# A change to a kernel

A Trainium2 kernel in raw Bass. Each change is traced through the code before it is run; then its result is given, and at the end why.

## The inputs

From the reference program:

~~~python
D_MODEL = 1024
BATCH = 1
SEQ = 256
DEPTH = 2
DEC_BATCH = 8
DEC_SEQ = 1
PAST_LEN = 256
PAGE_SIZE = 128
D_MIX = D_MODEL
HEAD_DIM = 64
GROUP_W = D_MIX // 4
C_A = GROUP_W
CONV_A_W = 31
H_B = GROUP_W // HEAD_DIM
DV_B = HEAD_DIM
DK_B = HEAD_DIM // 2
GLA_RANK = 16
GLA_TAU = 16.0
GLA_CHUNK = 64
C_C = GROUP_W
CONV_C_W = 3
H_D = GROUP_W // HEAD_DIM
DH_D = HEAD_DIM
Q_BLOCK = 128
FORGET_BIAS_INIT = 3.0
D_FF = ((8 * D_MODEL // 3 + 127) // 128) * 128
EPS = 1e-6
NEG_INF = -1e30
OFF_A = 0
N_A = 2 * C_A
OFF_B = OFF_A + N_A
N_B = 2 * H_B * DK_B + 2 * H_B * DV_B + GLA_RANK
OFF_C = OFF_B + N_B
N_C = 3 * C_C
OFF_D = OFF_C + N_C
N_D = 3 * H_D * DH_D + H_D
N_IN = OFF_D + N_D
kernel_name = 'hymba_style_conformer_gla_shortconv_fox_decoder_step'
F32 = jnp.float32
~~~

The reference program's inputs, by name, type and shape:

~~~text
x_prompt: float32 [1, 256, 1024]
x_sample: float32 [8, 1, 1024]
state_conv_a: float32 [2, 8, 30, 256]
state_gla: float32 [2, 8, 4, 32, 64]
state_conv_c: float32 [2, 8, 2, 256]
cache_k: float32 [2, 20, 128, 4, 64]
cache_v: float32 [2, 20, 128, 4, 64]
cache_logf: float32 [2, 20, 128, 4]
page_table: int32 [8, 2]
ffn1_pre_g: float32 [2, 1024]
ffn1_post_g: float32 [2, 1024]
ffn1_w_gate: float32 [2, 1024, 2816]
ffn1_w_up: float32 [2, 1024, 2816]
ffn1_w_down: float32 [2, 2816, 1024]
mix_pre_g: float32 [2, 1024]
mix_post_g: float32 [2, 1024]
w_in: float32 [2, 1024, 2836]
w_out: float32 [2, 1024, 1024]
a_conv_w: float32 [2, 31, 256]
a_conv_b: float32 [2, 256]
a_ln_g: float32 [2, 256]
a_ln_b: float32 [2, 256]
b_gate_w2: float32 [2, 16, 128]
b_gate_b: float32 [2, 128]
b_out_norm_g: float32 [2, 256]
c_conv_w: float32 [2, 3, 256]
d_forget_b: float32 [2, 4]
ffn2_pre_g: float32 [2, 1024]
ffn2_post_g: float32 [2, 1024]
ffn2_w_gate: float32 [2, 1024, 2816]
ffn2_w_up: float32 [2, 1024, 2816]
ffn2_w_down: float32 [2, 2816, 1024]
~~~

## The kernel

This version passes the check below. Parts that the changes do not touch are left out, as marked.

~~~python
from contextlib import ExitStack
import concourse.bass as bass
from concourse import mybir
F32 = mybir.dt.float32
F32R = mybir.dt.float32r
I32 = mybir.dt.int32
ALU = mybir.AluOpType
ACT = mybir.ActivationFunctionType
AX = mybir.AxisListType
P = 128
L = 2
D = 1024
TP, TD = 256, 8
NT = TP + TD
KD = D // P
FF = 2816
KF = FF // P
NPOOL, PAGE, NPAGES = 20, 128, 2
EPS = 1e-6
LN_HALF = -0.6931471805599453
TAPS_A, TAPS_C = 31, 3
H = 4
DK, DV, CH = 32, 64, 64
GLA_TAU = 16.0
COLS = KD * P
ALR, FG, BQ, BK, AV, AG, BG, BV, DQ, DKK, DVV, CB, CC, CX = 0, 1, 2, 3, 4, 6, 8, 10, 12, 14, 16, 18, 19, 20
# ... lines 27 to 43 left out
for _n, _w in (("ident", 128), ("ones", TP), ("blk", 128), ("tri", 3 * P), ("lvm", 7 * CH), ("rst", TP),
               ("hv", H * DV), ("hvt", 2 * P), ("sel", H * P), ("heads", 2 * P), ("dec", TD)):
# ... lines 46 to 49 left out
YB, YC, YD, YA = 0, 2, 4, 6
# ... lines 51 to 56 left out
INIT = {"split_done": RING, "unit_done": RING, "gu_read": 4, "y_scaled": 2, "silu_ready": 2, "act_ready": 2, "act_lo": 2,
        "hg_hi": 8, "h_sq": 8, "h_acc": 9, "hg_ready": 8, "y_acc": 1, "y_sum": 1, "stored": 1}
def decoder_kernel(nc, ins, outs, per, tally):
    with ExitStack() as ctx:
        def sb(name, shape, dt=F32, scope=ctx):
            return scope.enter_context(nc.sbuf_tensor(name, shape, dt))
# ... lines 63 to 78 left out
        y_acc = sb("y_acc", [P, NT])
        h_acc = sb("h_acc", [P, NT])
# ... lines 81 to 83 left out
        with ExitStack() as scope:
            act_hi = sb("act_hi", [P, KF, NT], F32R, scope)
            act_lo = sb("act_lo", [P, KF, NT], F32R, scope)
            gate_s = sb("gate_s", [P, 2, NT], F32, scope)
            up_s = sb("up_s", [P, 2, NT], F32, scope)
            silu_s = sb("silu_s", [P, 2, NT], F32, scope)
            act_s = sb("act_s", [P, 2, NT], F32, scope)
        proj = sb("proj", [P, 24, NT])
        ym_hi = sb("ym_hi", [P, KD, NT], F32R)
        ym_lo = sb("ym_lo", [P, KD, NT], F32R)
        lv = sb("lv", [P, 6, TP])
        lvf = lv[:, :, :].rearrange("p a b -> p (a b)")
        o_sq = lvf[:, 0:2 * NT].rearrange("p (a b) -> p a b", a=2)
# ... lines 97 to 106 stand in the diff
        a_prod = smT_flat[:, 0:2 * TD * TAPS_A].rearrange("p (c b t) -> p c b t", c=2, b=TD)
        lft = ln_t[0:H, :]
        vtok = sb("vtok", [P, 2, TP])
        kdt = sb("kdt", [P, 2, P])
        state = sb("state", [P, H, H * DV])
        v_diag = state[:, :, :].rearrange("p a (b v) -> p (a b) v", v=DV)
        st_tmp = sb("st_tmp", [P, TD, DV])
# ... lines 114 to 127 left out
        st = sb("st", [P, TD, DV])
        lfp = sb("lfp", [H * TD, TP])
        lfn = sb("lfn", [H * TD, 1])
        pages = sb("pages", [P, 16, TP])
        table = sb("table", [1, TD * NPAGES], I32)
        z_pad = lvf[:, 2 * NT:2 * NT + 2 * (TP + 2)].rearrange("p (a b) -> p a b", a=2)
        a_part, a_term = (y_acc, h_acc), (rs_y, ln_t)
        la, bc = z_t[:, 0, :], z_t[:, 1, :]
        soft, eb = h_sq[:, 0, :], h_sq[:, 1, :]
# ... lines 137 to 144 stand in the diff
        landed = [ctx.enter_context(nc.semaphore(f"landed{i}")) for i in range(RING)]
        x_in = [ctx.enter_context(nc.semaphore(f"x_in{k}")) for k in range(KD)]
        setup = ctx.enter_context(nc.semaphore("setup"))
        started = ctx.enter_context(nc.semaphore("started"))
        def sig(name, times=1, n=1):
            tally[name] = tally.get(name, 0) + n * times
            return S[name], n
# ... lines 152 to 154 left out
        def const(name, cols, part=P):
            return con[0:part, CON[name]:CON[name] + cols]
        ident, ones, blk = const("ident", P), const("ones", P), const("blk", P)
# ... lines 158 to 189 left out
        def round_unit(eng, lead, reps):
# ... lines 191 to 193 left out
            eng.activation(w_hi[:, slot, 0:w], raw[:, slot, 0:w], ACT.Copy).then_inc(*sig("hi_ready", reps))
# ... lines 195 to 201 left out
        def multiply_unit(eng, out, slot, x_hi, x_lo, tiles, k0, first, last, reps, ready=None):
            for k in range(tiles):
# ... lines 204 to 208 left out
                mm = eng.matmul(out, a_lo, x_hi[:, k0 + k, :], start=False, stop=(last and k == tiles - 1))
            mm.then_inc(*sig("unit_done", reps))
        def unit_bank(n):
            return ub[n if n < 4 else n % 2]
        def multiply_first(eng, l, phase, x_hi, x_lo, banks, widths, ready, count):
            for k in range(KD):
                for s in range(GROUP):
# ... lines 216 to 224 left out
                    mm = eng.matmul(out, a_lo, x_hi[:, k, :], start=False, stop=k == KD - 1)
                    if k == KD - 1:
                        mm.then_inc(*sig("unit_done"))
        block = ctx.enter_context(nc.Block())
        @block.sync
        def _(sp):
# ... lines 231 to 241 left out
            def load_past(l, s):
                def load(dst, src):
                    sp.dma_start(dst, ins[src][bass.ds(l, 1)].rearrange("a p c -> p (a c)")).then_inc(*sig("past", n=16))
                if s < TD * NPAGES:
# ... lines 246 to 251 left out
                    sp.dma_start(pages[:, s, :], ins["cache_k"][bass.ds(page, 1)].rearrange("a p c -> p (a c)"))\
                      .then_inc(*sig("keys_in", n=16))
# ... lines 254 to 268 left out
            def store_states(l, part):
# ... lines 270 to 279 left out
                if part == 2:
                    sp.wait_ge(*at(l, "b_S", 3))
# ... lines 282 to 320 left out
        def _(pe):
            def feed_forward(l, q):
                f = q // 2
                gu, dn = f"gu{f}", f"dn{f}"
                def gate_up(i, s, reps):
# ... lines 326 to 328 left out
                    multiply_unit(pe, ub[s][:, 0:NT], s, hg_hi, hg_lo, KD, 0, True, True, reps)
                pe.wait_ge(*at(l, "gu_read", f * 44))
                multiply_first(pe, l, gu, hg_hi, hg_lo, ub, [P] * GROUP, "hg_ready", 8 * (q - 1))
                pe.wait_ge(setup, 16 * 3)
                pe.wait_ge(*at(l, "h_acc", 9 * q))
                pe.matmul(NORM, ones, h_acc[:, :], start=True, stop=True).then_inc(*sig("h_sum"))
# ... lines 335 to 339 left out
                def down(i, s, reps):
# ... lines 341 to 344 left out
                    multiply_unit(pe, ub[s // 3 % 2][:, 0:NT], s % RING, act_hi, act_lo, DN_TILES[part], 8 * part,
                                  part == 0, part == 2, reps,
                                  ready=(lambda k: pe.wait_ge(*at(l, "act_lo", f * 22 + k + 1))) if s < 3 and reps == 1 else None)
# ... lines 348 to 352 left out
            def output_norm(l, q):
                pe.wait_ge(*at(l, "y_acc", 8 * q + 8))
                pe.matmul(NORM, ones, y_acc[:, :], start=True, stop=False)
# ... lines 356 to 358 left out
            def keep_warm(times):
                for _ in range(times):
                    pe.matmul(mb[0][:, 0:TP], ones, const("ones", TP), start=True, stop=True)
            def after(l, **counts):
                pe.wait_ge(setup, 16 * 3)
                for name, k in counts.items():
                    pe.wait_ge(*at(l, name, k))
            def rows(i):
# ... lines 367 to 382 stand in the diff
                    for j in range(2):
                        mm = pe.transpose(bank[:, (2 * g + j) * P:(2 * g + j + 1) * P], src[:, j, g * P:(g + 1) * P], ident)
# ... lines 385 to 399 stand in the diff
                    mm = pe.matmul(ub[2 + c % 2][:, (c // 2) * TP:(c // 2 + 1) * TP], kdt[rows(c % 2), c // 2, :], vtok[rows(c % 2), c // 2, :],
# ... lines 401 to 408 stand in the diff
                        if c:
                            pe.matmul(out, state[:, c - 1, j * P:(j + 1) * P], qe[:, c * CH:(c + 1) * CH], start=True, stop=False)
                        for i in range(2):
                            h = 2 * j + i
                            mm = pe.matmul(out[rows(i), :], vtok[rows(c % 2), c // 2, h * DV:(h + 1) * DV],
                                           scores[rows(c % 2), (c // 2 * H + h) * CH:(c // 2 * H + h + 1) * CH], start=c == 0, stop=True)
                mm.then_inc(*sig("b_o"))
                after(l, b_prod=1)
                for b in range(TD):
                    for i in range(2):
                        mm = pe.matmul(mb[2][rows(i), 2 * b:2 * b + 2], st_tmp[:, b, :], const("hv", H * DV)[:, i * DV::2 * DV], start=True, stop=True)
                mm.then_inc(*sig("b_od"))
            def gla_norm(l):
                after(l, b_osq=1, d_sm=2)
                for j in range(2):
                    mm = pe.matmul(mb[j][:, 0:NT], blk, o_sq[:, j, :], start=True, stop=True)
                mm.then_inc(*sig("b_gn"))
            def conv_sum(l):
                after(l, a_all=2, a_db=1, d_sm=4)
                for c in range(2):
                    mm = pe.matmul(ub[2][:, 0:NT], ones, ymix[:, YA + c, :], start=c == 0, stop=c == 1)
                mm.then_inc(*sig("a_sum"))
            def conv_var(l):
                after(l, a_sq=1)
                for c in range(2):
                    mm = pe.matmul(ub[3][:, 0:NT], ones, a_sqr[:, c, :], start=c == 0, stop=c == 1)
                mm.then_inc(*sig("a_var"))
            def fox_scores(l, h):
                after(l, d_qm=2, d_cf=2, proj=16, b_og=3)
                for out, q0, n in ((fox_bank[h][:, 0:P], 0, P), (fox_bank[h][:, P:3 * P], P, TP)):
                    pe.matmul(out, qm[:, h, q0:q0 + P], proj[:, DKK + h // 2, 0:n], start=True, stop=False)
                    mm = pe.matmul(out, const("sel", H * P, H)[:, h * P:(h + 1) * P], cf[:, 0:n], start=False, stop=True)
                mm.then_inc(*sig("d_sc"))
            def fox_transposes(l, h):
# ... lines 443 to 445 left out
                for i in range(3):
                    mm = pe.transpose(mb[h % 2][:, i * P:(i + 1) * P], sm[:, h, i * P:(i + 1) * P], ident)
                mm.then_inc(*sig("d_pT"))
            def fox_outputs(l):
                after(l, d_pt=4, d_vt=1)
                for h in range(H):
                    out = mb[2][rows(h % 2), h // 2 * TP:(h // 2 + 1) * TP]
                    pe.matmul(out, vtok[:, 0, h * DV:(h + 1) * DV], smT[:, h, 0:TP], start=True, stop=False)
                    mm = pe.matmul(out[:, P:TP], vtok[:, 1, h * DV:(h + 1) * DV], smT[:, h, TP:3 * P], start=False, stop=True)
                mm.then_inc(*sig("d_o"))
            def decode_scores(l, group):
                after(l, d_qm=2, keys_in=256)
                out = mb[3][:, 0:64].rearrange("p (g h b) -> p g h b", g=NPAGES, h=H)
                for b in range(4):
                    for j in range(2):
                        for g in range(NPAGES):
                            mm = pe.matmul(out[:, g, 2 * j:2 * j + 2, 4 * group + b], pages[:, (4 * group + b) * NPAGES + g, j * P:(j + 1) * P],
                                           qm[:, 2 * j:2 * j + 2, TP + 4 * group + b], start=True, stop=True)
                mm.then_inc(*sig("d_dsc"))
            def decode_new(l):
                after(l, d_pm=2, d_scs=1)
                pe.matmul(mb[3][0:32, 320:321], pm[:, :, :].rearrange("p h b -> p (h b)"), ones[:, 0:1], start=True, stop=True)\
                  .then_inc(*sig("d_new"))
            def decode_transposes(l):
                after(l, d_scs=1)
                for g in range(NPAGES):
                    mm = pe.transpose(mb[3][0:32, 64 + g * P:64 + (g + 1) * P], sct[:, 32 * g:32 * (g + 1)], ident)
                mm.then_inc(*sig("d_dT"))
            def decode_back(l):
                after(l, d_dp=2)
                for g in range(NPAGES):
                    pe.transpose(mb[3][:, 384 + 32 * g:384 + 32 * (g + 1)], sd[:, g * PAGE:(g + 1) * PAGE], ident[0:32, 0:32])
                for j in range(2):
                    mm = pe.matmul(mb[3][:, 480 + TD * j:480 + TD * (j + 1)], const("heads", 2 * P, 32)[:, j * P:(j + 1) * P], p_new[:, :],
                                   start=True, stop=True)
                mm.then_inc(*sig("d_dpT"))
            def decode_outputs(l, sequences):
                after(l, d_ptd=1, **{"values_in0" if sequences[-1] < 4 else "values_in1": 128})
                for b in sequences:
                    for j in range(2):
                        col = 448 + (j * TD + b) * 2
                        for g in range(NPAGES):
                            mm = pe.matmul(mb[3][:, col:col + 2], pages[:, b * NPAGES + g, j * P:(j + 1) * P],
                                           ptd[:, g, 2 * j:2 * j + 2, b], start=g == 0, stop=g == 1)
                mm.then_inc(*sig("d_dpv"))
            def mix(l, n):
                if n == 4:
                    after(l, proj=1)
                    pe.matmul(mb[2][:, 0:NT], par[0:16, PAR["wa2"]:PAR["wa2"] + P], proj[0:16, ALR, :], start=True, stop=True).then_inc(*sig("b_z"))
# ... lines 495 to 529 left out
            def mixer(l):
                multiply_first(pe, l, "in", hg_hi, hg_lo, ub, IN_WIDTH, "hg_ready", 0)
                pe.wait_ge(*at(l, "h_acc", 9))
                pe.matmul(NORM, ones, h_acc[:, :], start=True, stop=True).then_inc(*sig("h_sum"))
# ... lines 534 to 553 left out
        def _(act):
            def input_tile(l, q, k, gain):
                act.activation(hg_hi[:, k, :], resid[:, k, :], ACT.Copy, scale=gain[:, k:k + 1]).then_inc(*sig("hg_hi"))
                if k >= 2:
                    act.wait_ge(*at(l, "h_acc", 9 * q + k))
                act.activation(h_sq[:, k % 2, :], resid[:, k, :], ACT.Square).then_inc(*sig("h_sq"))
            def output_tile(l, q, n, bank, b, reps):
                act.wait_ge(*at(l, "y_acc", 8 * q + n))
# ... lines 562 to 580 left out
            def feed_forward(l, q):
# ... lines 582 to 596 left out
                def round_act(j, b, reps):
                    act.wait_ge(*at(l, "act_ready", f * 22 + j + 1))
                    act.activation(tile_of(act_hi, j), act_s[:, b, :], ACT.Copy).then_inc(*sig("act_hi", reps))
# ... lines 600 to 602 left out
                def down(i, s, reps, lead):
                    round_unit(act, lead, reps)
                    if s % 3 == 2:
                        n, b = i * 4 + s // 3, s // 3 % 2
                        act.wait_ge(S["unit_done"], l * UNITS + PHASES[dn][0] + i * 12 + s + 1 + RING)
                        output_tile(l, q, n, ub[b], b, reps)
                steps(act, dn, l, down, 12)
                boundary(l, q)
            def after(l, **counts):
                for name, k in counts.items():
                    act.wait_ge(*at(l, name, k))
            def rows(i):
                return slice(CH * i, CH * (i + 1))
# ... lines 616 to 621 left out
            def level_decays(l, i):
                after(l, b_D=2 * i if i < 7 else 13)
                if i >= 3:
                    after(l, b_kt=i - 2, b_qbl=i - 2)
                act.activation(lv[:, 2 + i % 2, :], lv[:, i % 2, :], ACT.Exp, scale=1 / GLA_TAU).then_inc(*sig("b_E"))
            def mix(l, n):
                if n == 5:
                    after(l, b_z=1)
                    softplus(l, soft[:, :], mb[2][:, 0:NT], par[:, PAR["ba"]:PAR["ba"] + 1], "b_sp")
# ... lines 631 to 633 left out
                if n == 4:
                    after(l, proj=3)
                    act.activation(proj[:, BQ, :], proj[:, BQ, :], ACT.Copy, scale=DK ** -0.5).then_inc(*sig("b_qs"))
                if n == 6:
                    after(l, b_bc=2)
                    act.activation(eb[:, :], bc[:, :], ACT.Exp, scale=1 / GLA_TAU).then_inc(*sig("b_eb"))
# ... lines 640 to 642 left out
                if n == 10:
                    act.preload_act_table(ACT.Sigmoid)
                    after(l, proj=10)
                    act.activation(proj[:, AG:AG + 2, :], proj[:, AG:AG + 2, :], ACT.Sigmoid).then_inc(*sig("a_sg"))
                    act.activation(sg[:, :, :], proj[:, BG:BG + 2, :], ACT.Sigmoid).then_inc(*sig("b_sg"))
# ... lines 648 to 656 stand in the diff
                        act.activation(qm[rows(i), i::2, :], proj[rows(i), DQ:DQ + 2, :], ACT.Copy).then_inc(*sig("d_qm"))
                if n == 16:
                    after(l, d_dsc=2)
                    act.activation(sct[:, :], mb[3][:, 0:64], ACT.Copy).then_inc(*sig("d_scs"))
                if n == 17:
                    after(l, b_o=1)
                    o = ymix[:, YB:YB + 2, 0:TP].rearrange("p j (g c t) -> p j g c t", g=2, c=2)
                    for c in range(2):
                        act.activation(o[:, :, :, c, :].rearrange("p j g t -> p g j t"), mb[c][:, 0:TP].rearrange("p (g j t) -> p g j t", g=2, j=2),
                                       ACT.Copy).then_inc(*sig("b_og"))
                    after(l, b_od=1)
                    act.activation(ymix[:, YB:YB + 2, TP:NT], mb[2][:, 0:16].rearrange("p (b j) -> p j b", j=2), ACT.Copy).then_inc(*sig("b_og"))
# ... lines 669 to 671 left out
                if n == 20:
                    after(l, d_vT=1)
                    act.activation(vtok[:, :, :].rearrange("p a b -> p (a b)"), mb[2][:, :], ACT.Copy).then_inc(*sig("d_vt"))
# ... lines 675 to 677 left out
                if n == 21:
                    after(l, d_dpT=1)
                    act.activation(ptd[:, :, :, :].rearrange("p g h b -> p (g h b)"), mb[3][:, 384:448], ACT.Copy).then_inc(*sig("d_ptd"))
                    after(l, b_gn=1)
                    for j in range(2):
                        act.activation(o_rs[:, j, :], mb[j][:, 0:NT], ACT.Ln, bias=biases[:, 0:1], scale=1.0 / DV).then_inc(*sig("b_rs"))
# ... lines 684 to 687 left out
                    for h in range(H):
                        for b, part in ((0, slice(0, P)), (1, slice(P, 3 * P))):
# ... lines 690 to 697 left out
                if n == 23:
                    after(l, a_var=1)
                    act.activation(a_rs[:, :], ub[3][:, 0:NT], ACT.Ln, bias=biases[:, 0:1], scale=1.0 / 256).then_inc(*sig("a_rsd"))
# ... lines 701 to 704 left out
                    act.activation(ymix[:, YD:YD + 2, 0:TP], mb[2][:, :].rearrange("p (a b) -> p a b", a=2), ACT.Copy).then_inc(*sig("d_y"))
# ... lines 706 to 709 left out
            def round_mixed(l, first):
                after(l, **{YB: dict(b_y=1), YA: dict(a_y=2), YD: dict(d_y=1, d_dy=2), YC: dict(c_y=1, c_y1=1)}[first])
                for k in (first, first + 1):
                    act.activation(ym_hi[:, k, :], ymix[:, k, :], ACT.Copy).then_inc(*sig("ym_hi"))
            def probabilities(l, h):
                after(l, d_pT=h + 1)
                act.activation(smT[:, h, :], mb[h % 2][:, 0:3 * P], ACT.Copy).then_inc(*sig("d_pt"))
# ... lines 717 to 735 left out
            for k in range(KD):
# ... lines 737 to 739 left out
                act.activation(hg_hi[:, k, :], resid[:, k, :], ACT.Copy, scale=gain0[:, k:k + 1]).then_inc(S["hg_hi"], 1)
                if k >= 2:
                    act.wait_ge(S["h_acc"], k)
# ... lines 743 to 749 left out
        def _(dve):
# ... lines 751 to 754 left out
            def boundary(l, q):
                dve.wait_ge(*at(l, "ry_ready", 2 * q + 2))
                for k in range(KD + 2):
# ... lines 758 to 762 left out
                    if 1 <= k <= KD:
                        dve.wait_ge(*at(l, "z_ready", 8 * q + k))
                        dve.tensor_tensor(resid[:, k - 1, :], resid[:, k - 1, :], z_t[:, (k - 1) % 2, :], ALU.add)\
# ... lines 766 to 768 left out
            def feed_forward(l, q):
                f = q // 2
                gu, dn = f"gu{f}", f"dn{f}"
                def gate_up(i, s, reps, lead):
# ... lines 773 to 776 left out
                    if s % 2:
                        dve.wait_ge(S["unit_done"], l * UNITS + PHASES[gu][0] + i * 4 + s + RING)
                        dve.wait_ge(*at(l, "silu_ready", f * 22 + j - 1))
                        dve.tensor_tensor(gate_s[:, b, :], ub[s - 1][:, 0:NT], rs_h[:, :], ALU.mult)\
                           .then_inc(*sig("gu_read", reps))
                        dve.wait_ge(S["unit_done"], l * UNITS + PHASES[gu][0] + i * 4 + s + 1 + RING)
                        dve.wait_ge(*at(l, "act_ready", f * 22 + j - 1))
                        dve.tensor_tensor(up_s[:, b, :], ub[s][:, 0:NT], rs_h[:, :], ALU.mult)\
# ... lines 785 to 788 left out
            def after(l, **counts):
                for name, k in counts.items():
                    dve.wait_ge(*at(l, name, k))
            def log_sigmoid(l, out, x, bias, minus, name):
                dve.tensor_scalar(out, x, bias, 0.0, ALU.add, ALU.min).then_inc(*sig(name))
                after(l, **{name: 1})
                dve.tensor_tensor(out, out, minus, ALU.subtract).then_inc(*sig(name))
            def level_exponents(l, i):
                if i >= 3:
                    after(l, b_E=i - 2)
                out = lv[:, i % 2, :]
                if i == 7:
                    b, out = (t.rearrange("p (n m) -> p n m", m=CH) for t in (bc[:, 0:TP], out))
                    dve.tensor_tensor(out, b[:, :, CH - 1:CH].to_broadcast([P, TP // CH, CH]), b, ALU.subtract).then_inc(*sig("b_D"))
                    return
                m = LEVELS[i]
                b, out = (t.rearrange("p (n two m) -> p n two m", two=2, m=m) for t in (bc[:, 0:TP], out))
                mid = b[:, :, 0, m - 1:m].to_broadcast([P, TP // (2 * m), m])
                dve.tensor_tensor(out[:, :, 0, :], mid, b[:, :, 0, :], ALU.subtract).then_inc(*sig("b_D"))
                dve.tensor_tensor(out[:, :, 1, :], b[:, :, 1, :], mid, ALU.subtract).then_inc(*sig("b_D"))
            def level_keys(l, i):
                after(l, b_E=i, proj=4)
                if i >= 3:
                    after(l, b_sc=i - 1)
# ... lines 813 to 826 stand in the diff
                        k = 2 * t + c
                        y, x, w = ymix[:, YA + c, 0:TP], a_pad[:, c, t:t + TP], par[:, PAR["acw"] + c * TAPS_A + t:PAR["acw"] + c * TAPS_A + t + 1]
                        if t == 0:
                            dve.tensor_scalar(y, x, w, par[:, PAR["acb"] + c:PAR["acb"] + c + 1], ALU.mult, ALU.add).then_inc(*sig("a_tap"))
                        else:
                            after(l, a_tap=k - 1)
                            dve.scalar_tensor_tensor(y, x, w, y, ALU.mult, ALU.add).then_inc(*sig("a_tap"))
            def mix(l, n):
                if n == 5:
                    after(l, b_z=1, b_sp=3)
                    log_sigmoid(l, la[:, :], mb[2][:, 0:NT], par[:, PAR["ba"]:PAR["ba"] + 1], soft[:, :], "b_la")
                    after(l, b_la=2)
                    dve.tensor_tensor_scan(bc[:, 0:TP], const("rst", TP), la[:, 0:TP], 0.0, ALU.mult, ALU.add).then_inc(*sig("b_bc"))
# ... lines 840 to 843 left out
                if n == 8:
# ... lines 845 to 847 left out
                    dve.tensor_tensor_scan(cf[:, 0:TP], const("ones", TP, H), lf[:, 0:TP], 0.0, ALU.mult, ALU.add).then_inc(*sig("d_cf"))
# ... lines 849 to 858 left out
                if n == 15:
                    after(l, b_kv=1, b_vb=1)
                    for c in range(2):
                        dve.tensor_tensor(state[:, c::2, :], ub[2 + c][:, :].rearrange("p (g v) -> p g v", g=2),
                                          const("hv", H * DV).unsqueeze(1).to_broadcast([P, 2, H * DV]), ALU.mult).then_inc(*sig("b_kvm"))
                    after(l, b_kvm=2)
                    for c in range(1, 4):
                        if c > 1:
# ... lines 867 to 873 stand in the diff
                    dve.tensor_tensor(st_tmp[:, :, :], st[:, :, :], proj[:, BQ, TP:NT].unsqueeze(2).to_broadcast([P, TD, DV]), ALU.mult)\
                       .then_inc(*sig("b_prod"))
                if n == 16:
                    after(l, past=PAST, lfn_in=16)
                    dve.tensor_tensor_scan(tail[:, :], const("ones", TP, H * TD), lfp[:, :], 0.0, ALU.mult, ALU.add).then_inc(*sig("d_ct"))
                    after(l, d_ct=1)
                    dve.tensor_tensor(dstat[:, 0:1], tail[:, TP - 1:TP], lfn[:, :], ALU.add).then_inc(*sig("d_ct"))
                    after(l, d_ct=2)
                    dve.tensor_scalar(tail[:, :], tail[:, :], -1.0, dstat[:, 0:1], ALU.mult, ALU.add).then_inc(*sig("d_ct"))
                if n == 18:
                    after(l, a_dp=2)
                    dve.tensor_reduce(ymix[:, YA:YA + 2, TP:NT], a_prod[:, :, :, :], AX.X, ALU.add).then_inc(*sig("a_dr"))
                    after(l, a_dr=1)
                    dve.tensor_tensor(ymix[:, YA:YA + 2, TP:NT], ymix[:, YA:YA + 2, TP:NT],
                                      par[:, PAR["acb"]:PAR["acb"] + 2].unsqueeze(2).to_broadcast([P, 2, TD]), ALU.add).then_inc(*sig("a_db"))
# ... lines 889 to 895 left out
                if n == 18:
                    after(l, d_dT=1, d_new=1, d_ct=3)
                    dve.scalar_tensor_tensor(sd[:, 0:TP], mb[3][0:H * TD, 64:64 + TP], DV ** -0.5, tail[:, :], ALU.mult, ALU.add).then_inc(*sig("d_ds"))
                    dve.tensor_scalar(sd[:, TP:TP + 1], mb[3][0:H * TD, 320:321], DV ** -0.5, None, ALU.mult).then_inc(*sig("d_ds"))
                    after(l, d_ds=2)
                    dve.tensor_reduce(dstat[:, 1:2], sd[:, :], AX.X, ALU.max, negate=True).then_inc(*sig("d_dmx"))
                if n == 19:
# ... lines 903 to 907 left out
                    dve.tensor_scalar(p_new[:, :], const("dec", TD, H * TD), sd[:, TP:TP + 1], None, ALU.mult).then_inc(*sig("d_dp"))
                if n in TAPS:
                    conv_taps(l, *TAPS[n])
                if n == 20:
                    after(l, a_tap=2 * A_DVE, a_ptap=2 * (TAPS_A - A_DVE))
                    for c in range(2):
                        dve.tensor_tensor(ymix[:, YA + c, 0:TP], ymix[:, YA + c, 0:TP], a_part[c][:, 0:TP], ALU.add).then_inc(*sig("a_all"))
                if n == 21:
# ... lines 916 to 924 left out
                    for b, part in ((0, slice(0, P)), (1, slice(P, 3 * P))):
                        dve.tensor_tensor(sm[:, :, part], sm[:, :, part],
                                          stats[:, 2, b * H:(b + 1) * H].unsqueeze(2).to_broadcast([P, H, P * (b + 1)]), ALU.mult).then_inc(*sig("d_pn"))
                if n == 22:
                    rest_mixed(l, YB)
                    after(l, a_sum=1)
                    for c in range(2):
                        dve.scalar_tensor_tensor(ymix[:, YA + c, :], ub[2][:, 0:NT], -1.0 / 256, ymix[:, YA + c, :], ALU.mult, ALU.add)\
                           .then_inc(*sig("a_cen"))
                if n == 24:
                    after(l, a_rsd=2)
                    dve.tensor_tensor(ymix[:, YA:YA + 2, :], ymix[:, YA:YA + 2, :], a_rs[:, :].unsqueeze(1).to_broadcast([P, 2, NT]), ALU.mult)\
# ... lines 937 to 944 left out
                    for t in range(TAPS_C):
                        for y_t, z_t1 in ((y[:, 0:TP], z[:, t:t + TP]), (y[:, TP:NT], z_dec[:, 1, :, t])):
                            if t == 0:
                                dve.tensor_scalar(y_t, z_t1, w[t], None, ALU.mult).then_inc(*sig("c_t1"))
                            else:
                                dve.scalar_tensor_tensor(y_t, z_t1, w[t], y_t, ALU.mult, ALU.add).then_inc(*sig("c_t1"))
# ... lines 951 to 953 left out
                    dve.tensor_tensor(d_tmp[:, :].rearrange("p (j b) -> p j b", j=2), mb[3][:, 480:496].rearrange("p (j b) -> p j b", j=2),
                                      proj[:, DVV:DVV + 2, TP:NT], ALU.mult).then_inc(*sig("d_dt"))
                    after(l, d_dt=1)
                    for i in range(2):
                        r = slice(CH * i, CH * (i + 1))
                        dve.tensor_tensor(ymix[r, YD:YD + 2, TP:NT], mb[3][r, 448 + i:480:2].rearrange("p (j b) -> p j b", j=2),
                                          d_tmp[r, :].rearrange("p (j b) -> p j b", j=2), ALU.add).then_inc(*sig("d_dy"))
# ... lines 961 to 965 left out
            def biased(l, h):
                after(l, d_sc=h + 1)
                dve.scalar_tensor_tensor(sm[:, h, :], fox_bank[h][:, 0:3 * P], DV ** -0.5, const("tri", 3 * P), ALU.mult, ALU.add).then_inc(*sig("d_sm"))
            def mixer(l):
                def evacuate(n):
                    m = IN_WIDTH[n]
                    dve.wait_ge(S["unit_done"], l * UNITS + PHASES["in"][0] + n + 1 + RING)
                    dve.tensor_tensor(proj[0:m, n, :], unit_bank(n)[0:m, 0:NT], rs_h[0:m, :], ALU.mult).then_inc(*sig("proj"))
                def inp(i, s, reps, lead):
                    rest_unit(dve, lead, reps)
                    if s == 1:
                        dve.wait_ge(*at(l, "rh_ready", 4))
                    if s >= 1:
                        evacuate(s - 1)
                    mix(l, s)
                steps(dve, "in", l, inp, 24)
                evacuate(23)
                mix(l, 24)
                for first in range(2, KD, 2):
                    rest_mixed(l, first)
# ... lines 986 to 1005 left out
        def _(pool):
            def output_squares(l, q):
                pool.wait_ge(*at(l, "y_sum", q))
                pool.tensor_tensor(y_acc[:, :], con[:, 0:NT], con[:, 0:NT], ALU.subtract).then_inc(*sig("y_acc"))
                for n in range(KD - 1):
                    pool.wait_ge(*at(l, "y_sq", 8 * q + n + 1))
                    pool.wait_ge(*at(l, "y_acc", 8 * q + n + 1))
                    pool.tensor_tensor(y_acc[:, :], y_acc[:, :], y_sq[:, n % 2, :], ALU.add).then_inc(*sig("y_acc"))
            def input_squares(l, q):
                pool.wait_ge(*at(l, "h_sum", q + 1))
                pool.tensor_tensor(h_acc[:, :], con[:, 0:NT], con[:, 0:NT], ALU.subtract).then_inc(*sig("h_acc"))
                for k in range(KD):
                    pool.wait_ge(*at(l, "h_sq", 8 * q + k + 1))
                    pool.wait_ge(*at(l, "h_acc", 9 * q + k + 1))
                    pool.tensor_tensor(h_acc[:, :], h_acc[:, :], h_sq[:, k % 2, :], ALU.add).then_inc(*sig("h_acc"))
            def feed_forward(l, q):
                f = q // 2
                def product(j, b, reps):
                    pool.wait_ge(*at(l, "gu_read", f * 44 + 2 * j + 2))
                    pool.wait_ge(*at(l, "silu_ready", f * 22 + j + 1))
                    pool.wait_ge(*at(l, "act_lo", f * 22 + j - 1))
                    pool.tensor_tensor(act_s[:, b, :], silu_s[:, b, :], up_s[:, b, :], ALU.mult).then_inc(*sig("act_ready", reps))
                def rest(j, b, reps):
                    pool.wait_ge(*at(l, "act_hi", f * 22 + j + 1))
                    pool.tensor_tensor(tile_of(act_lo, j), act_s[:, b, :], tile_of(act_hi, j).bitcast(F32), ALU.subtract)\
                        .then_inc(*sig("act_lo", reps))
# ... lines 1032 to 1041 left out
            def after(l, **counts):
                for name, k in counts.items():
                    pool.wait_ge(*at(l, name, k))
            def mix(l, n):
                if n == 0:
                    pool.wait_ge(setup, 16 * 3)
                    pool.wait_ge(S["unit_done"], l * UNITS + PHASES["in"][0] + RING)
                    after(l, stored=0)
                    zero = con[:, 0:2 * (TAPS_A - 1)].rearrange("p (a b) -> p a b", a=2)
                    pool.tensor_tensor(a_pad[:, :, 0:TAPS_A - 1], zero, zero, ALU.subtract).then_inc(*sig("a_z"))
# ... lines 1052 to 1069 stand in the diff
                    pool.tensor_tensor(a_dec[:, :, :, TAPS_A - 1], proj[:, AV:AV + 2, TP:NT], proj[:, AG:AG + 2, TP:NT], ALU.mult)\
                        .then_inc(*sig("a_in"))
                if n == 12:
                    after(l, proj=12, b_eb=1)
                    for j in range(2):
                        pool.tensor_tensor(v_diag[:, j * TD:(j + 1) * TD, :], proj[:, BV + j, TP:NT].unsqueeze(2).to_broadcast([P, TD, DV]),
                                           const("lvm", CH).unsqueeze(1).to_broadcast([P, TD, CH]), ALU.mult).then_inc(*sig("b_vx"))
                    pool.tensor_tensor(st[:, :, :], st[:, :, :], eb[:, TP:NT].unsqueeze(2).to_broadcast([P, TD, DV]), ALU.mult).then_inc(*sig("b_sde"))
                    after(l, b_sg=1)
                    pool.tensor_tensor(sg[:, :, :], sg[:, :, :], proj[:, BG:BG + 2, :], ALU.mult).then_inc(*sig("b_gs"))
                if n == 14:
                    after(l, b_kvd=1, b_sde=1)
                    pool.tensor_tensor(st[:, :, :], st[:, :, :], st_tmp[:, :, :], ALU.add).then_inc(*sig("b_sd"))
                    after(l, a_in=2)
                    for c in range(2):
                        pool.tensor_tensor(a_prod[:, c, :, :], a_dec[:, c, :, :],
                                           par[:, PAR["acw"] + c * TAPS_A:PAR["acw"] + (c + 1) * TAPS_A].unsqueeze(1).to_broadcast([P, TD, TAPS_A]),
                                           ALU.mult).then_inc(*sig("a_dp"))
                if n in (13, 15, 17):
                    first = A_DVE + (n - 13) // 2 * (TAPS_A - A_DVE) // 3
                    for t in range(first, A_DVE + ((n - 13) // 2 + 1) * (TAPS_A - A_DVE) // 3):
                        done = 2 * (t - A_DVE)
                        for c in range(2):
                            x = a_pad[:, c, t:t + TP]
                            w = par[:, PAR["acw"] + c * TAPS_A + t:PAR["acw"] + c * TAPS_A + t + 1].to_broadcast([P, TP])
# ... lines 1095 to 1101 left out
                        if t > A_DVE:
                            for c in range(2):
                                after(l, a_pmul=done - 1 + c)
                                pool.tensor_tensor(a_part[c][:, 0:TP], a_part[c][:, 0:TP], a_term[c][:, 0:TP], ALU.add).then_inc(*sig("a_ptap"))
                if n == 16:
                    after(l, d_qm=2, proj=16)
                    for j in range(2):
                        pool.tensor_tensor(pm[:, 2 * j:2 * j + 2, :], qm[:, 2 * j:2 * j + 2, TP:NT],
                                           proj[:, DKK + j, TP:NT].unsqueeze(1).to_broadcast([P, 2, TD]), ALU.mult).then_inc(*sig("d_pm"))
                if n == 24:
                    short_conv(l)
            def short_conv(l):
# ... lines 1114 to 1120 left out
                for t in range(TAPS_C):
                    out = c_tmp if t else y
                    w = par[:, PAR["ccw"] + t:PAR["ccw"] + t + 1]
                    pool.tensor_tensor(out[:, 0:TP], z[:, t:t + TP], w.to_broadcast([P, TP]), ALU.mult).then_inc(*sig("c_t"))
                    pool.tensor_tensor(out[:, TP:NT], z_dec[:, 0, :, t], w.to_broadcast([P, TD]), ALU.mult).then_inc(*sig("c_t"))
                    done += 2
                    if t:
                        after(l, c_t=done)
                        pool.tensor_tensor(y, y, c_tmp, ALU.add).then_inc(*sig("c_t"))
# ... lines 1130 to 1134 left out
            pool.memset(h_acc[:, :], 0.0).then_inc(S["h_acc"], 1)
            for k in range(KD):
                pool.wait_ge(S["h_sq"], k + 1)
                pool.wait_ge(S["h_acc"], k + 1)
                pool.tensor_tensor(h_acc[:, :], h_acc[:, :], h_sq[:, k % 2, :], ALU.add).then_inc(S["h_acc"], 1)
# ... lines 1140 to 1146 left out
OUTS = {"h": (P, KD, NT), "kv": (L, P, 4 * NT), "pf": (L, H, TP), "sf": (L, H * TD, 1), "sb": (L, P, TD * DV), "pc": (L, P, 2, 2),
        "pa": (L, P, 2, TAPS_A - 1), "sa": (L, P, 2 * TD * TAPS_A), "sc": (L, P, 2 * TD * TAPS_C)}
for _h in range(H):
    OUTS[f"pb{_h}"] = (L, DK, DV)
def states_in(a, g):
    import numpy as np
    f = np.ascontiguousarray
    for n, taps in (("a", TAPS_A), ("c", TAPS_C)):
        rows = np.zeros((L, P, 2, TD, taps), np.float32)
        rows[..., 0:taps - 1] = g[f"state_conv_{n}"].reshape(L, TD, taps - 1, 2, P).transpose(0, 4, 3, 1, 2)
        a[f"state_{n}"] = rows.reshape(L, P, 2 * TD * taps)
    a["state_b"] = f(g["state_gla"].transpose(0, 2, 3, 1, 4)).reshape(L, P, TD * DV)
    a["cache_k"] = f(g["cache_k"].reshape(L * NPOOL, PAGE, 2, P).transpose(0, 3, 2, 1)).reshape(L * NPOOL, P, 2 * PAGE)
    a["cache_v"] = f(g["cache_v"]).reshape(L * NPOOL, PAGE, H * DV)
    a["cache_f"] = f(g["cache_logf"].transpose(0, 1, 3, 2)).reshape(L * NPOOL, H, PAGE)
    a["table"] = f(g["page_table"]).reshape(1, TD * NPAGES)
def results(r):
    import numpy as np
    h = r["h"].transpose(2, 1, 0).reshape(NT, D)
    kv = r["kv"].reshape(L, P, 2, 2, NT).transpose(2, 0, 4, 3, 1).reshape(2, L, NT, H, DV)
    rows = {n: r["s" + n].reshape(L, P, 2, TD, taps)[..., 1:] for n, taps in (("a", TAPS_A), ("c", TAPS_C))}
    pa, pc = (r[n].transpose(0, 3, 2, 1).reshape(L, 1, -1, 2 * P) for n in ("pa", "pc"))
    sa, sc = (rows[n].transpose(0, 3, 4, 2, 1).reshape(L, TD, -1, 2 * P) for n in ("a", "c"))
    pb = np.stack([r[f"pb{i}"] for i in range(H)], 1).reshape(L, 1, H, DK, DV)
    sb = r["sb"].reshape(L, H, DK, TD, DV).transpose(0, 3, 1, 2, 4)
# ... lines 1172 to 1179 left out
PERS = {
    "past": 304, "keys_in": 256, "stored": 192, "lfn_in": 16, "values_in0": 128, "values_in1": 128, "unit_done":
    168, "h_sum": 3, "y_sum": 3, "b_z": 1, "b_sc": 7, "b_vT": 1, "b_kdT": 1, "b_vb": 1, "b_kv": 1, "d_dsc": 2,
    "b_o": 1, "b_od": 1, "d_new": 1, "d_dT": 1, "d_sc": 4, "d_vT": 1, "b_gn": 1, "d_dpT": 1, "d_dpv": 2,
    "a_sum": 1, "d_pT": 4, "a_var": 1, "d_o": 1, "hi_ready": 168, "rh_ready": 6, "silu_ready": 44, "act_hi": 44,
    "y_sq": 24, "y_scaled": 24, "ry_ready": 6, "hg_hi": 24, "h_sq": 24, "b_qs": 1, "b_sp": 3, "b_eb": 1, "b_E":
    7, "d_sp": 3, "a_sg": 1, "b_sg": 1, "b_vt": 1, "b_kdt": 1, "d_qm": 2, "d_scs": 1, "b_og": 3, "b_osq": 1,
# ... lines 1187 to 1196 stand in the diff
def packed(a, k, n):
    import numpy as np
    return np.ascontiguousarray(a.reshape(L, k, P, n, P).transpose(0, 3, 2, 1, 4)).reshape(L * n, P, k * P)
def kernel(**inputs):
    import numpy as np
# ... lines 1202 to 1214 left out
    rows = [order[t - t % 2] + t % 2 for t in range(KD)]
    a["w_out"] = packed(g["w_out"].reshape(L, KD, P, D)[:, rows].reshape(L, D, D), KD, KD)
    w = g["w_in"]
    off_b, off_c, off_d = 512, 512 + 784, 512 + 784 + 768
    at = {ALR: off_b + 768, FG: off_d + 768, BQ: off_b, BK: off_b + 128, AV: 0, AV + 1: 128, AG: 256, AG + 1: 384,
          BG: off_b + 512, BG + 1: off_b + 640, BV: off_b + 256, BV + 1: off_b + 384}
# ... lines 1221 to 1251 left out
    def const(name, x):
        con[0:x.shape[0], CON[name]:CON[name] + x.shape[1]] = x
# ... lines 1254 to 1279 left out
~~~

## The check

Each version is built for the chip and then run in the instruction-level simulator with its race detector on. The run must end, and the outputs must be finite and agree with the reference within bounds. A version can fail by a data race, a semaphore race, a deadlock, NaN or inf, wrong values, a read of memory that it has not written, or a refusal by the build. The simulator fills memory that was never written with NaN and refuses most reads of bytes that still belong to an earlier tile. The race detector takes semaphore waits and drains, with what follows from them, as order. Queue order serves between TensorE's matmuls and transposes, except in the row-tile case below; on another engine it does not order a compute instruction's write after an earlier compute instruction's read, whatever the distance. It also counts as data races, when nothing orders them, two engines on one PSUM bank and 32-partition quadrant, reads included; two matmuls from different row tiles of one tiling mode into one bank and quadrant; and two Pool instructions in which different Q7 cores both read or both write the same 16 partitions, the cores being counted from each operand's start partition. A wait on an engine's compute instruction covers its earlier compute instructions. Most reads of SBUF or PSUM bytes last written under another tensor's name are refused, padding included.

## Change 1, to the kernel above

~~~diff
--- before.py
+++ after.py
@@ -97,10 +97,9 @@
         o_rs = lvf[:, 2 * NT:4 * NT].rearrange("p (a b) -> p a b", a=2)
         c_tmp = lvf[:, 0:NT]
         with ExitStack() as scope:
-            q_heads = sb("q_heads", [P, H, TP], F32, scope)
-            q_lv = sb("q_lv", [P, H, TP], F32, scope)
+            q_lv = sb("q_lv", [P, 2, TP], F32, scope)
+            qe = sb("qe", [P, TP], F32, scope)
             scores = sb("scores", [P, 512], F32, scope)
-            level = sb("level", [P, 512], F32, scope)
         sm = sb("sm", [P, H, 3 * P])
         smT = sb("smT", [P, H, 3 * P])
         smT_flat = smT[:, :, :].rearrange("p a b -> p (a b)")
@@ -137,8 +136,11 @@
         a_rs = h_sq[:, 0, :]
         a_sqr = sg
         lf, cf = y_sq[0:H, 0, :], y_sq[0:H, 1, :]
-        ub = [ctx.enter_context(nc.psum_tensor(f"ub{i}", [P, 512], F32)) for i in range(4)]
-        mb = [ctx.enter_context(nc.psum_tensor(f"mb{i}", [P, 512], F32)) for i in range(4, 8)]
+        ub = [ctx.enter_context(nc.psum_tensor(f"ub{i}", [P, 512], F32)) for i in range(2)]
+        quad = ctx.enter_context(nc.psum_tensor("quad", [P, H * 512], F32))
+        ub += [quad[:, h * 512:(h + 1) * 512] for h in range(2)]
+        mb = [quad[:, h * 512:(h + 1) * 512] for h in range(2, 4)]
+        mb += [ctx.enter_context(nc.psum_tensor(f"mb{i}", [P, 512], F32)) for i in range(6, 8)]
         NORM = mb[3][:, 0:NT]
         fox_bank = (mb[0], mb[1], ub[2], ub[3])
         S = {n: ctx.enter_context(nc.semaphore(n)) for n in per}
@@ -367,16 +369,18 @@
                 return slice(CH * i, CH * (i + 1))
             def gla_level(l, i):
                 if i == 0:
-                    after(l, b_qb0=1)
-                    k_in, q_in = proj[:, BK, :], q_heads
+                    after(l, b_qs=1)
+                    k_in, q_in = proj[:, BK, :], proj[:, BQ, :]
                 else:
                     after(l, b_kt=i, b_qbl=i)
-                    k_in, q_in = lv[:, 4 + i % 2, :], q_lv
+                    k_in, q_in = lv[:, 4 + i % 2, :], q_lv[:, i % 2, :]
                 if i >= 2:
                     after(l, b_msk=i - 1)
                 for c in range(4):
-                    mm = pe.matmul(ub[2 + i % 2][rows(c % 2), (c // 2) * TP:(c // 2 + 1) * TP], k_in[:, c * CH:(c + 1) * CH],
-                                   q_in[:, :, c * CH:(c + 1) * CH], start=True, stop=True)
+                    for h in range(H):
+                        r, col = slice(DK * h, DK * (h + 1)), h * 512 + i % 2 * P + c // 2 * CH
+                        mm = pe.matmul(quad[rows(c % 2), col:col + CH], k_in[r, c * CH:(c + 1) * CH], q_in[r, c * CH:(c + 1) * CH],
+                                       start=True, stop=True)
                 mm.then_inc(*sig("b_sc"))
             def transposes(bank, src, name):
                 for g in range(2):
@@ -385,15 +389,15 @@
                 mm.then_inc(*sig(name))
             def gla_tokens(l):
                 after(l, proj=12)
-                transposes(mb[0], proj[:, BV:BV + 2, :], "b_vT")
+                transposes(mb[2], proj[:, BV:BV + 2, :], "b_vT")
                 after(l, b_kt=7)
                 for g in range(2):
-                    mm = pe.transpose(mb[1][:, g * P:(g + 1) * P], lv[:, 5, g * P:(g + 1) * P], ident)
+                    mm = pe.transpose(mb[1][:, TP + g * P:TP + (g + 1) * P], lv[:, 5, g * P:(g + 1) * P], ident)
                 mm.then_inc(*sig("b_kdT"))
             def gla_updates(l):
-                after(l, b_vx=2)
+                after(l, b_vx=2, b_msk=7)
                 for j in range(2):
-                    mm = pe.matmul(mb[2][:, :], const("hvt", P * 2)[:, j * P:(j + 1) * P], v_diag[:, j * TD:(j + 1) * TD, :], start=j == 0, stop=j == 1)
+                    mm = pe.matmul(mb[0][:, :], const("hvt", P * 2)[:, j * P:(j + 1) * P], v_diag[:, j * TD:(j + 1) * TD, :], start=j == 0, stop=j == 1)
                 mm.then_inc(*sig("b_vb"))
                 after(l, b_vt=1, b_kdt=1, b_msk=7)
                 for c in range(4):
@@ -401,8 +405,7 @@
                                    start=True, stop=True)
                 mm.then_inc(*sig("b_kv"))
             def gla_outputs(l):
-                after(l, b_S=3, b_asc=6, b_qe=1)
-                qe = proj[:, BQ, :]
+                after(l, b_S=3, b_kvd=1, b_msk=7, b_qe=1)
                 for c in (1, 0, 3, 2):
                     for j in range(2):
                         out = mb[c % 2][:, (c // 2 * 2 + j) * CH:(c // 2 * 2 + j + 1) * CH]
@@ -648,9 +651,9 @@
                     act.preload_act_table_set("natural_log_exp_and_others")
                 if n == 14:
                     after(l, b_vT=1)
-                    act.activation(vtok[:, :, :].rearrange("p a b -> p (a b)"), mb[0][:, :], ACT.Copy).then_inc(*sig("b_vt"))
+                    act.activation(vtok[:, :, :].rearrange("p a b -> p (a b)"), mb[2][:, :], ACT.Copy).then_inc(*sig("b_vt"))
                     after(l, b_kdT=1)
-                    act.activation(kdt[:, :, :].rearrange("p a b -> p (a b)"), mb[1][:, 0:TP], ACT.Copy).then_inc(*sig("b_kdt"))
+                    act.activation(kdt[:, :, :].rearrange("p a b -> p (a b)"), mb[1][:, TP:512], ACT.Copy).then_inc(*sig("b_kdt"))
                 if n == 14:
                     after(l, proj=14, d_qz=1)
                     for i in range(2):
@@ -813,14 +816,16 @@
                 dve.tensor_tensor(lv[:, 4 + i % 2, :], proj[:, BK, 0:TP], lv[:, 2 + i % 2, :], ALU.mult).then_inc(*sig("b_kt"))
             def level_mask(l, i):
                 after(l, b_sc=i + 1)
-                if i >= 2:
-                    after(l, b_asc=i - 1)
-                out = (level if i else scores)[:, :].rearrange("p (a t) -> p a t", t=CH)
-                mask = const("lvm", 7 * CH)[:, i * CH:(i + 1) * CH].unsqueeze(1).to_broadcast([P, 8, CH])
-                dve.tensor_tensor(out, ub[2 + i % 2][:, :].rearrange("p (a t) -> p a t", t=CH), mask, ALU.mult).then_inc(*sig("b_msk"))
                 if i:
-                    after(l, b_msk=i + 1)
-                    dve.tensor_tensor(scores[:, :], scores[:, :], level[:, :], ALU.add).then_inc(*sig("b_asc"))
+                    after(l, b_msk=i)
+                at_i = i % 2 * P
+                found = quad[:, :].rearrange("p (h x) -> p h x", h=H)[:, :, at_i:at_i + P].rearrange("p h (g t) -> p g h t", g=2)
+                out = scores[:, :].rearrange("p (g h t) -> p g h t", g=2, h=H)
+                mask = const("lvm", 7 * CH)[:, i * CH:(i + 1) * CH].unsqueeze(1).unsqueeze(1).to_broadcast([P, 2, H, CH])
+                if i == 0:
+                    dve.tensor_tensor(out, found, mask, ALU.mult).then_inc(*sig("b_msk"))
+                else:
+                    dve.copy_predicated(out, mask.bitcast(I32), found).then_inc(*sig("b_msk"))
             def conv_taps(l, first, last):
                 for t in range(first, last):
                     for c in range(2):
@@ -867,7 +872,7 @@
                             after(l, b_S=c - 1)
                         dve.scalar_tensor_tensor(state[:, c, :], state[:, c - 1, :], eb[:, (c + 1) * CH - 1:(c + 1) * CH], state[:, c, :],
                                                  ALU.mult, ALU.add).then_inc(*sig("b_S"))
-                    dve.tensor_tensor(st_tmp[:, :, :], mb[2][:, :].rearrange("p (b v) -> p b v", v=DV),
+                    dve.tensor_tensor(st_tmp[:, :, :], mb[0][:, :].rearrange("p (b v) -> p b v", v=DV),
                                       proj[:, BK, TP:NT].unsqueeze(2).to_broadcast([P, TD, DV]), ALU.mult).then_inc(*sig("b_kvd"))
                 if n == 16:
                     after(l, b_sd=1)
@@ -1052,18 +1057,14 @@
                     zero = con[:, 0:H * NT].rearrange("p (a b) -> p a b", a=H)
                     pool.tensor_tensor(qm[:, :, :], zero, zero, ALU.subtract).then_inc(*sig("d_qz"))
                 if n == 4:
-                    after(l, b_qs=1)
-                    pool.tensor_tensor(q_heads[:, :, :], proj[:, BQ, 0:TP].unsqueeze(1).to_broadcast([P, H, TP]),
-                                       const("hv", H * DV)[:, ::DV].unsqueeze(2).to_broadcast([P, H, TP]), ALU.mult).then_inc(*sig("b_qb0"))
-                    after(l, b_eb=1, b_qb0=1)
-                    pool.tensor_tensor(proj[:, BQ, 0:TP], proj[:, BQ, 0:TP], eb[:, 0:TP], ALU.mult).then_inc(*sig("b_qe"))
+                    after(l, b_qs=1, b_eb=1)
+                    pool.tensor_tensor(qe[:, :], proj[:, BQ, 0:TP], eb[:, 0:TP], ALU.mult).then_inc(*sig("b_qe"))
                 if 6 <= n <= 11:
                     i = n - 5
                     after(l, b_E=i)
-                    if i >= 2:
-                        after(l, b_sc=i)
-                    pool.tensor_tensor(q_lv[:, :, :], q_heads[:, :, :], lv[:, 2 + i % 2, :].unsqueeze(1).to_broadcast([P, H, TP]), ALU.mult)\
-                        .then_inc(*sig("b_qbl"))
+                    if i >= 3:
+                        after(l, b_sc=i - 1)
+                    pool.tensor_tensor(q_lv[:, i % 2, :], proj[:, BQ, 0:TP], lv[:, 2 + i % 2, :], ALU.mult).then_inc(*sig("b_qbl"))
                 if n == 10:
                     after(l, a_sg=1, past=PAST)
                     pool.tensor_tensor(a_pad[:, :, TAPS_A - 1:], proj[:, AV:AV + 2, 0:TP], proj[:, AG:AG + 2, 0:TP], ALU.mult).then_inc(*sig("a_in"))
@@ -1187,10 +1188,10 @@
     "d_dex": 1, "d_vt": 1, "d_ptd": 1, "b_rs": 4, "d_ex": 8, "ym_hi": 8, "a_sq": 1, "d_pt": 4, "a_rsd": 2,
     "d_y": 1, "a_y": 2, "split_done": 168, "par_ready": 1, "gu_read": 88, "z_ready": 24, "h_ready": 24,
     "hg_ready": 24, "proj": 24, "b_la": 2, "b_bc": 2, "b_D": 13, "b_kt": 7, "b_msk": 7, "d_lf": 2, "d_cf": 2,
-    "b_asc": 6, "a_tap": 40, "b_kvm": 2, "b_S": 3, "b_kvd": 1, "b_prod": 1, "d_ct": 3, "a_dr": 1, "a_db": 1,
+    "a_tap": 40, "b_kvm": 2, "b_S": 3, "b_kvd": 1, "b_prod": 1, "d_ct": 3, "a_dr": 1, "a_db": 1,
     "d_ds": 2, "d_dmx": 1, "d_sm": 4, "d_dri": 1, "d_dp": 2, "d_mx": 2, "a_all": 2, "b_t": 2, "b_y": 1, "d_ri":
     1, "d_pn": 2, "ym_ready": 8, "a_cen": 2, "a_nrm": 1, "c_z1": 3, "c_t1": 6, "c_y1": 1, "d_dt": 1, "d_dy": 2,
-    "act_ready": 44, "act_lo": 44, "y_acc": 24, "h_acc": 27, "a_z": 1, "d_qz": 1, "b_qb0": 1, "b_qe": 1,
+    "act_ready": 44, "act_lo": 44, "y_acc": 24, "h_acc": 27, "a_z": 1, "d_qz": 1, "b_qe": 1,
     "b_qbl": 6, "a_in": 2, "b_vx": 2, "b_sde": 1, "b_gs": 1, "a_ptap": 22, "a_pmul": 20, "b_sd": 1, "a_dp": 2,
     "d_pm": 2, "c_z": 3, "c_t": 8, "c_y": 1
 }
~~~

### Trace

1. Hunks in order.
 - SBUF scope: `q_heads` and `level` go. `q_lv` shrinks to [P,2,TP], `qe` [P,TP] is new, `scores` stays.
 - PSUM: `quad` covers four banks, with `ub[2]`, `ub[3]`, `mb[0]`, `mb[1]` as its banks 0 to 3. `mb[2]`, `mb[3]` stay separate.
 - `gla_level`: 16 matmuls, one per chunk and head, head h into quad bank h, columns `i % 2 * P + c // 2 * CH`. Waits are `b_qs=1` for i=0, then `b_kt=i, b_qbl=i`, and `b_msk=i-1` from i=2.
 - `gla_tokens`: the v transposes move to `mb[2]`, the kd transposes to `mb[1]` columns 256 to 511.
 - `gla_updates`: `b_vb` into `mb[0]`, with `b_msk=7`. `gla_outputs`: waits `b_kvd=1, b_msk=7` replace `b_asc=6`.
 - ACT `b_vt`, `b_kdt` and DVE `b_kvd` follow those moves.
 - `level_mask`: a multiply at i=0, then `copy_predicated` straight into `scores`.
 - Pool: `qe` written apart, `q_lv` slot i%2. The counts `b_asc`, `b_qb0` leave PERS.

2. SBUF layout. Is the freed scope still covered? In fp32 words per partition the old scope held 1024+1024+512+512 = 3072 and the new one holds 512+256+512 = 1280. After the scope closes, `sm` takes 1536 and `smT` 1536. All 1280 words lie under `sm`, and no peak grows. `sm` is first written by `biased`, which waits on `d_sc`, and `fox_scores` waits `b_og=3`, which follows `b_o`, the last PE read of `qe` and `scores`. The lifetimes are ordered.

3. Who writes the new names? `qe` is written whole by `pool.tensor_tensor(qe[:, :], ...)` and read after `b_qe=1`. `q_lv` slot 1 is written at i=1, slot 0 at i=2. `scores` is filled in all 512 columns by the i=0 multiply. No unwritten read remains there.

4. `q_lv` reuse. At i=3 Pool writes slot 1 after `b_sc=2`, and `b_sc` 2 marks level 1, the last reader of slot 1. At i=6 it waits `b_sc=5`, level 4, slot 0. Slots hold.

5. Head matmuls. `k_in[r, ...]` and `q_in[r, ...]` start at partition 0, 32, 64 or 96, with K=32. Output is 64 partitions at 0 or 64, N=64. Could different row tiles meet in one bank? Row tile h always goes to quad bank h, so heads 0 to 3 land in four different banks. Every matmul is a complete `start=True, stop=True` group, so clearing bits in the bank harms no open sum. This hazard is avoided.

6. Values. Key token is the output partition, query token the column. `scores` is viewed as (g h t), as `gla_outputs` indexes it: `(c // 2 * H + h) * CH`. `qe` keeps raw `proj[:, BQ]` intact, which the later `q_lv` products now need. Replacing a masked sum by predicated copies agrees if the level masks are disjoint; their fill is left out, while the binary split in `level_exponents` points to disjoint blocks.

7. DVE legality. `found` is the only PSUM tensor input, spanning four banks; the Trainium skill's page on engine details says trn2 can read several PSUM banks with one instruction. The output is in SBUF, and the mask is a same-width int32 view. Nothing printed refuses it.

8. Level 0 needs BK and evacuated unit banks. `b_qs` follows `proj=3`, while BK and the read of `ub[3]` need `proj=4`. Old `b_qb0` also followed only `b_qs`, so any covering wait would be in the left-out PE lines. Open, not a finding.

9. Does the ping-pong still separate PE from DVE? Level i writes all four quad banks at columns 0 to 127 for even i, 128 to 255 for odd i. Mask i reads the same four banks at the same half. Take i=3: PE waits `b_kt=3`, `b_qbl=3`, and `after(l, b_msk=i - 1)`, that is `b_msk=2`, which marks masks 0 and 1. Mask 2 increments `b_msk` to 3, so it may still be reading columns 0 to 127 while level 3 writes columns 128 to 255 of those banks. Bytes are disjoint; bank and quadrant are the same. Before the change the halves were `ub[2 + i % 2]`, two banks. The Trainium skill's PSUM page says two engines on one bank and quadrant collide even at disjoint columns. At i=1 no `b_msk` wait exists at all against mask 0; at i=6, `b_msk=5` leaves mask 5 free.

10. Can another wait cover mask i-1? `b_qbl=i` comes from Pool, which for i=3 waits `b_E=3` and `b_sc=2`, neither waiting on mask 2. `b_E=3` leads back to `b_D` and `b_kt=1`. `b_kt=3` comes from DVE `level_keys(3)` and covers earlier DVE instructions, so it would cover mask 2 only if that mask is issued first. The DVE call order lies in left-out lines. The printed evidence points the other way: `level_keys` at i=3 explicitly waits `b_sc=2`, which mask 1 already waits for through `b_sc=i + 1`. That wait, like PE's `b_msk=i-1`, is needed only if the masks trail the keys. The suspicion stays alive.

11. The kd transposes. They wait `b_kt=7` and write `mb[1]` columns 256 to 511, quad bank 3. Mask 6 reads columns 0 to 127 of that bank. Keeping clear of columns 0 to 255 fits masks that may still be running, and column separation does not remove a bank conflict. The same missing order appears again; `b_msk=7` is waited for only later, in `gla_updates`.

12. Remaining moves. `b_vb` into `mb[0]` waits `b_msk=7`, and `gla_outputs` waits `b_kvd=1` before overwriting it. `b_kdt=1` precedes `b_kv`, so ACT's read of `mb[1]` ends before `b_o` writes it. `b_vt=1` likewise frees `mb[2]` before `b_od`. `keep_warm` writes `mb[0]`, now quad bank 2; its calls are left out. Each removed `b_asc` and `b_qb0` wait goes with its increment.

13. Weighing. Layout, values, slots and count removals hold. The first expected fault is level i against mask i-1 on the four quad banks, then the kd transposes against mask 6. An unseen DVE order with each mask ahead of the next level's keys would save it. The forecast is a data race by PSUM bank conflict, with some room for that order.

Verdict before the run: it fails with a data race (chance of passing: 27 in 100).

### Result

The version failed with a data race.

~~~text
PsumBankConflict: PSUM bank conflict (core 0): PE WRITE(quad) and the earlier DVE READ(quad) both use PSUM bank 2, partitions 0-31, and nothing orders them: the earlier instruction is DVE instruction #181 and engine PE is only synchronized with DVE instructions through #175.
Prior Instruction I-8090 : DVE TensorTensor wait:S[b_sc]>=R[DVE_tmp_8067] out=[dt.float32@scores_set:[[512, 128], [1, 512]]] in=[dt.float32@quad_set:[[2048, 128], [64, 2], [512, 4], [1, 64]], dt.float32@con_set+896:[[2888, 128], [0, 2], [0, 4], [1, 64]]] op=AluOpType.mult  update:S[b_msk]++1
Current Instruction I-3445 :  PE Matmult wait:S[b_qbl]>=R[PE_tmp_3442] out=[dt.float32@quad_set+128:[[2048, 64], [1, 64]]] in=[dt.float32@q_lv_set+256:[[512, 32], [1, 64]], dt.float32@lv_set+1280:[[1536, 32], [1, 64]]] start_tensor_calc=True stop_tensor_calc=True tile_size=(32, 64) tile_position=(0, 0) 
~~~

## Trying a fix

Steps 9 and 11. The PE write `quad_set+128` is level 1, the DVE `mult` read (#181) mask 0, both on PSUM bank 2; PE is synchronized only through #175. Each level must wait for `b_msk=i`, and the kd transposes for `b_msk=7`; four-bank head placement stays.

~~~diff
--- before.py
+++ after.py
@@ -373,8 +373,6 @@
                     k_in, q_in = proj[:, BK, :], proj[:, BQ, :]
                 else:
-                    after(l, b_kt=i, b_qbl=i)
+                    after(l, b_kt=i, b_qbl=i, b_msk=i)
                     k_in, q_in = lv[:, 4 + i % 2, :], q_lv[:, i % 2, :]
-                if i >= 2:
-                    after(l, b_msk=i - 1)
                 for c in range(4):
                     for h in range(H):
@@ -391,5 +389,5 @@
                 after(l, proj=12)
                 transposes(mb[2], proj[:, BV:BV + 2, :], "b_vT")
-                after(l, b_kt=7)
+                after(l, b_kt=7, b_msk=7)
                 for g in range(2):
                     mm = pe.transpose(mb[1][:, TP + g * P:TP + (g + 1) * P], lv[:, 5, g * P:(g + 1) * P], ident)
~~~

Mask i-1 now ends before level i writes any quad bank, and mask 6 before the kd transposes. Mask i-1 itself needs only level i-1, so the data dependences form no cycle. The risk is a deadlock if the left-out DVE order puts a mask behind a unit that PE issues later, or a second bank conflict such as `keep_warm` in `mb[0]`. The waits already used between these engines make a fitting order the likelier case. Chance of passing: 66 in 100.

The patched version passed the check.

The run confirms that the waits close the reported race without a deadlock; the version was not run on a chip. The patch cures the fault. It gives up the overlap of level i with mask i-1, and of the kd transposes with the last masks. The `b_msk=7` hunk was not tested alone. The cause's "must wait" is too strong for the kd transposes: a bank that no other engine uses at that time would also serve. The forecast's "needs only level i-1" leaves out the previous mask.

## Why change 1 failed

Both the message and the Trainium skill's PSUM page give the rule: two engines on one bank and quadrant need an order, whatever the columns. The kernel before the change alternated whole banks with `ub[2 + i % 2]`, so a level could run beside the previous mask.

A chip would be harmed if the two accesses overlapped: that page reports PSUM_COLLISION and wrong data from colliding reads. This kernel on a chip: not run.

The trace in hindsight. The forecast was right. Step 9 decided it, including the reported pair: "At i=1 no `b_msk` wait exists at all against mask 0".

Step 10 inferred from the waits that the masks trail the keys; #175 against #181 confirms that mask 0 lay beyond what PE had waited for. Step 11's second conflict, kd transposes in `mb[1]` against mask 6, was not reported by the failing run. The patched version adds `b_msk=7` there, and its pass does not show whether that wait was needed. Steps 8 and 12 left BK's cover and `keep_warm` open on unseen lines. The patched version passed with the lines of both unchanged, so neither is a fault that the check finds in that version. Its new waits come after level 0 and so do not help BK's cover, but they may order a later `keep_warm`.

To carry over. When double-buffering between TensorE writes and VectorE reads moves from alternate PSUM banks to column halves of the same banks, check that every write is ordered after the immediately preceding read of its bank and quadrant, by its own wait or through other waits, the first trip included.
